# A change to a kernel

A Trainium2 kernel in raw Bass for eight cores. Each change is traced through the code before it is run; then its result is given, and at the end why.

## The inputs

From the reference program:

~~~python
D_MODEL = 1024
BATCH = 32
SEQ = 256
DEPTH = 2
DEC_BATCH = 4
DEC_SEQ = 2048
PAST_LEN = 256
GRID_W = 64
POOL_WIDTH = D_MODEL // 4
POOL_GROUPS = 4
POOL_GROUP_DIM = POOL_WIDTH // POOL_GROUPS
POOL_WINDOWS = (2, 4, 8, 16)
HY_WIDTH = D_MODEL // 4
HY_ORDER = 2
HY_DIRS = 2
HY_BANDS = 16
HY_EMB = 1 + 2 * HY_BANDS
HY_FFN = 64
HY_SHORT = 3
HY_TARGET = 1e-2
HY_FAST = 0.3
HY_SLOW = 1.5
NA_HEAD_DIM = 64
NA_WIDTH = D_MODEL // 2
NA_HEADS = NA_WIDTH // NA_HEAD_DIM
NA_MAX_KH = 8
NA_KW = 16
MIX_WIDTH = POOL_WIDTH + HY_WIDTH + NA_WIDTH
IN_WIDTH = POOL_WIDTH + (HY_ORDER + 1) * HY_WIDTH + 3 * NA_WIDTH
D_FF = 4 * D_MODEL
N_MOD = 6
NORM_EPS = 1e-6
Q_BLOCK = 128
def setup_inputs(seed: int = 0) -> dict:
    key = jax.random.key(seed)
    ks = jax.random.split(key, 32)
    f32 = jnp.float32
    D = D_MODEL
    def nrm(k, shape, scale):
        return scale * jax.random.normal(k, shape, f32)
    return {
        "x_prompt": nrm(ks[0], (BATCH, SEQ, D), 1.0),
        "x_sample": nrm(ks[1], (DEC_BATCH, DEC_SEQ, D), 1.0),
        "cache_k": nrm(ks[2], (DEC_BATCH, DEPTH, PAST_LEN, NA_HEADS, NA_HEAD_DIM), 1.0),
        "cache_v": nrm(ks[3], (DEC_BATCH, DEPTH, PAST_LEN, NA_HEADS, NA_HEAD_DIM), 1.0),
        "c": nrm(ks[4], (DEC_BATCH, D), 1.0),
        "c_ctx": nrm(ks[5], (D,), 1.0),
        "norm1_g": 1.0 + nrm(ks[6], (DEPTH, D), 0.02),
        "norm2_g": 1.0 + nrm(ks[7], (DEPTH, D), 0.02),
        "w_mod": nrm(ks[8], (DEPTH, D, N_MOD * D), 0.5 * D ** -0.5),
        "b_mod": nrm(ks[9], (DEPTH, N_MOD * D), 0.01),
        "w_in": nrm(ks[10], (DEPTH, D, IN_WIDTH), D ** -0.5),
        "pool_w": nrm(ks[11], (DEPTH, POOL_GROUPS, POOL_GROUP_DIM, POOL_GROUP_DIM), POOL_GROUP_DIM ** -0.5),
        "pool_scale": 1.0 + nrm(ks[12], (DEPTH, POOL_WIDTH), 0.1),
        "hy_conv_w": nrm(ks[13], (DEPTH, HY_SHORT, (HY_ORDER + 1) * HY_WIDTH), HY_SHORT ** -0.5),
        "hy_conv_b": nrm(ks[14], (DEPTH, (HY_ORDER + 1) * HY_WIDTH), 0.01),
        "hy_f1_w": nrm(ks[15], (DEPTH, HY_EMB, HY_FFN), 2.0 * HY_EMB ** -0.5),
        "hy_f1_b": nrm(ks[16], (DEPTH, HY_FFN), 0.1),
        "hy_f1_freq": 1.0 + nrm(ks[17], (DEPTH, HY_FFN), 0.1),
        "hy_f2_w": nrm(ks[18], (DEPTH, HY_FFN, HY_FFN), 2.0 * HY_FFN ** -0.5),
        "hy_f2_b": nrm(ks[19], (DEPTH, HY_FFN), 0.1),
        "hy_f2_freq": 1.0 + nrm(ks[20], (DEPTH, HY_FFN), 0.1),
        "hy_f3_w": nrm(ks[21], (DEPTH, HY_FFN, HY_DIRS * HY_ORDER * HY_WIDTH), HY_FFN ** -0.5),
        "hy_bias": nrm(ks[22], (DEPTH, HY_ORDER, HY_WIDTH), 0.1),
        "q_norm_g": 1.0 + nrm(ks[23], (DEPTH, NA_HEAD_DIM), 0.02),
        "k_norm_g": 1.0 + nrm(ks[24], (DEPTH, NA_HEAD_DIM), 0.02),
        "rel_bias": nrm(ks[25], (DEPTH, NA_HEADS, 2 * NA_MAX_KH - 1, 2 * NA_KW - 1), 0.1),
        "w_out": nrm(ks[26], (DEPTH, MIX_WIDTH, D), MIX_WIDTH ** -0.5),
        "w_up": nrm(ks[27], (DEPTH, D, D_FF), D ** -0.5),
        "w_down": nrm(ks[28], (DEPTH, D_FF, D), D_FF ** -0.5),
    }
~~~

## The kernel

This version passes the check below. Parts that the changes do not touch are left out, as marked.

~~~python
import numpy as np
import ml_dtypes
import concourse.bass as bass
import concourse.mybir as mybir
from concourse.bass_utils import run_bass_kernel_spmd
F32 = mybir.dt.float32
BF16 = mybir.dt.bfloat16
ALU = mybir.AluOpType
AF = mybir.ActivationFunctionType
AX = mybir.AxisListType
NPBF = ml_dtypes.bfloat16
D = 1024
NT = 2048
NTILE = 16
NCH = 8
# ... lines 16 to 19 left out
PI_C = 3.14159
MAGIC = 12582912.0
TWO_PI = 6.283185307179586
C_N1G, C_N2G, C_BMOD, C_PSC, C_CW, C_CB, C_HB = 0, 8, 16, 64, 66, 84, 90
PL = 94
C_COND = 2 * PL
C_FLAG = C_COND + 8
C_EPS = C_FLAG + 1
C_TAU0 = C_EPS + 1
C_SGN = C_TAU0 + 16
NV = C_SGN + 1
class Arena:
# ... lines 32 to 53 left out
    def s(self, name, shape, dt):
        t = self._alloc(name, shape, dt, self.cur)
        self.cur += self._bytes(shape, dt)
        assert self.cur <= self.TOP, f"SBUF overflow at {name}: {self.cur}"
        return t
    def reset(self, to=None):
        self.cur = self.persist if to is None else to
    def at(self, name, shape, dt, off):
        return self._alloc(name, shape, dt, off)
    def mark(self):
        return self.cur
# ... lines 65 to 80 left out
    def at(self, n):
        return self.base + n
def build_nc():
# ... lines 84 to 86 left out
    x_in = din("x_in", [NT, D])
# ... lines 88 to 104 left out
    wn_d = din("wn", [128, 16, 128], BF16)
# ... lines 106 to 118 left out
    pe, act, dve, pool, sp = nc.tensor, nc.scalar, nc.vector, nc.gpsimd, nc.sync
    A = Arena(nc)
    psS0 = nc.alloc_psum_tensor("psS0", [128, 1024], F32)
    psS1 = nc.alloc_psum_tensor("psS1", [128, 1024], F32)
    psO = nc.alloc_psum_tensor("psO", [128, 512], F32)
    psG = nc.alloc_psum_tensor("psG", [128, 1024], F32)
    psT = nc.alloc_psum_tensor("psT", [128, 1024], BF16)
    BANKS = [psG[:, 0:512], psG[:, 512:1024], psO[:, :], psS0[:, 0:512], psS0[:, 512:1024],
             psS1[:, 0:512], psS1[:, 512:1024]]
    smallt = A.p("small", [128, NV], F32)
    sfilt = A.p("sfilt", [128, 4], F32)
    silu_c = A.p("silu_c", [128, 8], BF16)
    identb = A.p("identb", [128, 128], BF16)
    identf = A.p("identf", [128, 128], F32)
# ... lines 133 to 135 left out
    nw = A.p("nw", [128, 2, 12], F32)
    PRE_X = A.mark()
    xT = A.p("xT", [128, NCH, NT], F32)
    HT_OFF = A.mark()
    hT = A.p("hT", [128, NCH, NT], BF16)
    WN = A.p("wnext", [128, 8, 768], BF16)
    def sm(col, n=1):
        return smallt[:, col:col + n]
    eps_ap = sm(C_EPS)
    sigs = {}
    def sig(name):
        if name not in sigs:
            sigs[name] = Sig(nc, name)
        return sigs[name]
    def closes(**counts):
        for name, n in counts.items():
            sigs[name].base += n
# ... lines 153 to 166 left out
    sp.dma_start(out=smallt[:, :], in_=small).then_inc(const_ld.h, 16)
    sp.dma_start(out=sfilt[:, :], in_=sfilt_d).then_inc(const_ld.h, 16)
    sp.dma_start(out=identb[:, :], in_=identb_d).then_inc(const_ld.h, 16)
    sp.dma_start(out=identf[:, :], in_=identf_d).then_inc(const_ld.h, 16)
    sp.dma_start(out=onesm[:, :], in_=onesm_d).then_inc(const_ld.h, 16)
# ... lines 172 to 175 left out
    def wsrc(src, r0, r1, c0, c1):
        return src[r0:r1, c0:c1].rearrange("(k p) c -> p k c", p=128)
    wn_ld = sig("wn_ld")
    def pool_prefetch(kind, l, hh=0, parts=(0, 1, 2)):
        if kind == "pool":
            pool.dma_start(out=WN[:, :, 0:256], in_=wsrc(w_in[l], 0, D, 0, 256)).then_inc(wn_ld.h, 16)
            return 1
        if kind == "attn":
            for part in parts:
                c0 = 1024 + part * 512 + hh * 256
                pool.dma_start(out=WN[:, :, part * 256:(part + 1) * 256],
                               in_=wsrc(w_in[l], 0, D, c0, c0 + 256)).then_inc(wn_ld.h, 16)
            return len(parts)
        pool.dma_start(out=WN[:, :, :], in_=wsrc(w_in[l], 0, D, 256, 1024)).then_inc(wn_ld.h, 16)
        return 1
    ada_mm = sig("ada_mm")
    pm = BANKS[6]
    def pe_ada(wmt, j0, ncols, silu_c):
        for jc in range(ncols):
            for k in range(8):
                m = pe.matmul(pm[:, j0 + jc:j0 + jc + 1], lhsT=wmt[:, k, jc * 128:(jc + 1) * 128],
                              rhs=silu_c[:, k:k + 1], start=(k == 0), stop=(k == 7))
        m.then_inc(ada_mm.h, 1)
    NADA = 6
# ... lines 200 to 236 stand in the diff
        wm_ld = [sig("wm_ld0"), sig("wm_ld1")]
# ... lines 238 to 254 stand in the diff
        def sp_prog():
            sp.dma_start(out=zT[:, :], in_=zT_d).then_inc(flt_ld.h, 16)
            for l in range(2):
                sp.dma_start(out=w1[:, l * 64:(l + 1) * 64], in_=f1_w[l]).then_inc(flt_ld.h, 16)
            sp.wait_ge(w2_zero.h, w2_zero.at(1))
# ... lines 260 to 265 stand in the diff
                sp.dma_start(out=ring[n % NR][:, :, :],
                             in_=fwd_d[n % 16].rearrange("p (s f) -> p s f", s=16)).then_inc(fw_ld[n % NR].h, 16)
            def store(n):
                l, j, ri = n // 16, n % 16 // 2, n % 2
                sp.wait_ge(kst_done.h, kst_done.at(2 * n + 2))
                for o in range(2):
# ... lines 272 to 294 stand in the diff
        def pool_prog():
            def slab(sl):
                if sl >= 2:
# ... lines 298 to 314 stand in the diff
                if n >= 2:
                    pool.wait_ge(kh_st[n % 2].h, kh_st[n % 2].at(32 * (n // 2)))
                pool.tensor_tensor(out=kst[n % 2][:, 0, :], in0=ke[:, :], in1=ko[:, :],
                                   op=ALU.add).then_inc(kst_done.h, 1)
                pool.tensor_tensor(out=kst[n % 2][:, 1, :], in0=ke[:, :], in1=ko[:, :],
                                   op=ALU.subtract).then_inc(kst_done.h, 1)
            return n_wn
        def pe_prog():
            def ada(sl):
                if sl == 0:
# ... lines 325 to 340 stand in the diff
                    pe.wait_ge(wnt_ld.h, wnt_ld.at(16))
                if g == 16:
                    pe.wait_ge(rnf_done.h, rnf_done.at(2))
                pe.wait_ge(abs_done.h, abs_done.at(g + 1))
                for cb in range(2):
# ... lines 346 to 351 stand in the diff
                for par in range(2):
                    ev, mm = ((ke_ev, ke_mm), (ko_ev, ko_mm))[par]
                    if n >= 1:
# ... lines 355 to 556 stand in the diff
        n_wn = pool_prog()
        pe_prog()
# ... lines 559 to 565 stand in the diff
                          op=ALU.add).then_inc(mod_sum.h, 1)
        mod_sum.base += 1
    def ada_scale(l, which):
        cg, cs = ((C_N1G, 8), (C_N2G, 32))[which]
        dve.wait_ge(mod_sum.h, mod_sum.base)
        dve.scalar_tensor_tensor(out=modA[:, l, which * 8:(which + 1) * 8], in0=modv[:, l, cs:cs + 8],
                                 scalar=1.0, in1=sm(l * PL + cg, 8), op0=ALU.add, op1=ALU.mult)
    mod_sum = sig("mod_sum")
    sqa_done, sqd_done, ssq_mm, ln_done, rstd_done, xs_done, hn_done = (
        sig("sqa_done"), sig("sqd_done"), sig("ssq_mm"), sig("ln_done"), sig("rstd_done"), sig("xs_done"),
        sig("hn_done"))
    def norm_scratch(where=None):
        o = A.mark() if where is None else where
        rstd = [A.at(f"rstd{i}", [128, 512], F32, o + 2048 * i) for i in range(2)]
        tmpn = [A.at(f"tmpn{i}", [128, 512], F32, o + 4096 + 2048 * i) for i in range(2)]
        if where is None:
            A.reset(o + 8192)
        return rstd, tmpn
    def act_squares(b, ks, ready=None):
        bs = slice(b * 512, (b + 1) * 512)
        for k in ks:
            if ready is not None:
                act.wait_ge(ready[0], ready[1] + k)
            i = act.activation(out=hT[:, k, bs], in_=xT[:, k, bs], func=AF.Square)
        i.then_inc(sqa_done.h, 1)
    def dve_squares(b, ks):
        bs = slice(b * 512, (b + 1) * 512)
        for k in ks:
            i = dve.tensor_tensor(out=hT[:, k, bs], in0=xT[:, k, bs], in1=xT[:, k, bs], op=ALU.mult)
        i.then_inc(sqd_done.h, 1)
    def pe_ssq(b, bank):
        for k in range(8):
            m = pe.matmul(bank, lhsT=onesm[:, :], rhs=hT[:, k, b * 512:(b + 1) * 512], start=(k == 0), stop=(k == 7))
        m.then_inc(ssq_mm.h, 1)
    def act_rstd(b, bank, rstd):
        act.wait_ge(ssq_mm.h, ssq_mm.at(b + 1))
        if b >= 2:
            act.wait_ge(xs_done.h, xs_done.at(8 * (b - 1)))
        act.activation(out=rstd[b % 2][:, :], in_=bank, func=AF.Ln, bias=eps_ap).then_inc(ln_done.h, 1)
        act.wait_ge(ln_done.h, ln_done.at(b + 1))
        act.activation(out=rstd[b % 2][:, :], in_=rstd[b % 2][:, :], func=AF.Exp, scale=-0.5).then_inc(rstd_done.h, 1)
    def dve_scale(l, which, b, rstd, tmpn):
        bs = slice(b * 512, (b + 1) * 512)
        dve.wait_ge(rstd_done.h, rstd_done.at(b + 1))
        for k in range(8):
            n = b * 8 + k
            if n >= 2:
                dve.wait_ge(hn_done.h, hn_done.at(n - 1))
            dve.scalar_tensor_tensor(out=tmpn[n % 2][:, :], in0=xT[:, k, bs],
                                     scalar=modA[:, l, which * 8 + k:which * 8 + k + 1], in1=rstd[b % 2][:, :],
                                     op0=ALU.mult, op1=ALU.mult).then_inc(xs_done.h, 1)
    def act_shift(l, which, b, k, tmpn):
        n = b * 8 + k
        c = 24 * which + k
        act.wait_ge(xs_done.h, xs_done.at(n + 1))
        act.activation(out=hT[:, k, b * 512:(b + 1) * 512], in_=tmpn[n % 2][:, :], func=AF.Identity,
                       bias=modv[:, l, c:c + 1]).then_inc(hn_done.h, 1)
    def norm_closes(n_sqd):
        closes(sqa_done=4, sqd_done=n_sqd, ssq_mm=4, ln_done=4, rstd_done=4, xs_done=32, hn_done=32)
# ... lines 625 to 640 left out
    def dve_wout(l, gate_col):
        for n in range(32):
            dc, b = n // 4, n % 4
            bs = slice(b * 512, (b + 1) * 512)
# ... lines 645 to 654 left out
    def sp_attn_tables(l, hh, tables):
        ebt, _, gkrow, gtmp = tables
        sp.dma_start(out=gkrow[:, :], in_=gqk[l, :, 512:768]).then_inc(sig("gk_ld").h, 16)
        sp.dma_start(out=gtmp[:, :], in_=gcol[l]).then_inc(sig("gt_ld").h, 16)
# ... lines 659 to 665 left out
    def pool_phase(l):
# ... lines 667 to 729 left out
        def act_prog():
# ... lines 731 to 738 left out
            for n in range(8):
                b, gp = n // 2, n % 2
                act.wait_ge(yp_mm.h, yp_mm.at(n + 1))
                act.activation(out=ypT[:, gp, b * 512:(b + 1) * 512], in_=BANKS[n % 4], func=AF.Identity,
                               scale=sm(lo + C_PSC + gp)).then_inc(yp_ev.h, 1)
# ... lines 744 to 758 left out
        closes(apool_ld=16, wblk_zero=1, wblk_ld=64, pup_mm=16, pup_ev0=8, pup_ev1=8, band_mm=16, band_ev0=8,
               band_ev1=8, yp_mm=8, yp_ev=8, wn_ld=16 * n_wn)
        stage_barrier()
        return ypT, tables
    def attn_phase(l, hh, ypT, tables):
# ... lines 764 to 790 left out
        def bc64(t, first, n, width):
            a_ = t[:, :]
# ... lines 793 to 817 left out
        def pool_qkv():
# ... lines 819 to 823 left out
            def half(q):
# ... lines 825 to 844 left out
        def pe_qkv():
# ... lines 846 to 868 left out
            def tr(i):
# ... lines 870 to 874 left out
                for c in range(2):
                    m = pe.transpose(out=QTB[:, c * 128:(c + 1) * 128], in_=qkb[i % 3][:, c * 128:(c + 1) * 128],
                                     identity=identb[:, :])
# ... lines 878 to 897 left out
        def act_qkv():
# ... lines 899 to 905 left out
            def kt(i):
# ... lines 907 to 909 left out
                act.activation(out=KT[:, :, i * 128:(i + 1) * 128],
                               in_=KTB.rearrange("p (c t) -> p c t", c=2), func=AF.Identity,
                               scale=gprod[:, 0:1]).then_inc(kt_done.h, 1)
# ... lines 913 to 984 left out
        closes(ebt_ld0=16, ebt_ld1=16, ebt_ld2=16, ebt_ld3=16, gk_ld=16, gt_ld=16, kc_ld=16, vc_ld=16, kc_tr=1,
               kct_done=2, qk_mm=16, v_mm=16, gprod_done=1, v_ev=16, va_done=16, ss_done=16, rs_done=16,
               sq_done=16, qkb_done=16, knr_done=16, kn_done=16, q_tr=16, k_tr=16, qt_done=16, kt_done=16,
               v_st0=96, v_st1=80, v_st2=80, k_st0=96, k_st1=80, k_st2=80, ln_ss=16, eb_exp=16, ada_mm=NHALF)
        for s_ in wm_ld:
# ... lines 990 to 1130 left out
        closes(kz_zero=6, kz_done=80, sc_mm=80, sc_exp=80, bm_done=64, pv_mm=64, rcp_done=16, yt_done=16)
# ... lines 1132 to 1168 left out
        closes(y_tr=8, y_ev0=4, y_ev1=4)
# ... lines 1170 to 1173 left out
    def hyena_phase(l, ynaT):
# ... lines 1175 to 1183 left out
        sp.dma_start(out=tab[:, 0, :, :], in_=tab_d[0].rearrange("p (a m) -> p a m", a=8)).then_inc(tab_ld.h, 16)
        sp.dma_start(out=tab[:, 1, :, :], in_=tab_d[1].rearrange("p (a m) -> p a m", a=8)).then_inc(tab_ld.h, 16)
        mark = A.mark()
# ... lines 1187 to 1234 left out
        closes(hu_mm=24, hu_ev=48, cv_step=18, cv_done=6)
# ... lines 1236 to 1255 left out
        EB = [BANKS[0], BANKS[1], BANKS[2], psT[:, :].bitcast(F32)]
        OB = [BANKS[3], BANKS[4], BANKS[5], BANKS[6]]
# ... lines 1258 to 1264 left out
        u_done = sig("u_done")
# ... lines 1266 to 1279 left out
            def filters(o, j):
                n = o * 8 + j
                if n >= NKB:
                    sp.wait_ge(uv_done.h, uv_done.at(n - NKB + 1))
                sp.dma_start(out=kb[n % NKB][:, :, :, :],
                             in_=khat[l, o, j].rearrange("p (s r c) -> p s r c", s=2, r=2)
                             ).then_inc(kb_ld[n % NKB].h, 16)
# ... lines 1287 to 1379 left out
        def dve_fft():
            def gate_sum(o, par, n):
                cc, tb = n // 2, n % 2
                G = o * 8 + par * 4 + n
# ... lines 1384 to 1387 left out
            for o in range(2):
# ... lines 1389 to 1425 left out
                for n in range(4):
                    G = o * 8 + n
# ... lines 1428 to 1466 left out
        closes(z_tr=16, z_ev0=8, z_ev1=8, f_mm=16, od_ev=16, xpm_done=16, u_done=16, uv_done=16, y_done=16, pm_done=32,
               ie_mm=16, io_mm=32, gst_done=16, ze_new=8, zo_new=8)
# ... lines 1469 to 1481 left out
        rstd, tmpn = norm_scratch()
# ... lines 1483 to 1488 left out
        QB = [BANKS[4], BANKS[5]]
# ... lines 1490 to 1519 left out
            def slab(q):
                if q >= 2:
                    pool.wait_ge(ada_mm.h, ada_mm.at(q - 1))
                pool.dma_start(out=wms[q % 2][:, :, :],
                               in_=wsrc(w_mod[l + 1], 0, D, q * 512, (q + 1) * 512)).then_inc(wms_ld[q % 2].h, 16)
# ... lines 1525 to 1557 left out
            def ada(q):
                if q == 6:
                    pe.wait_ge(mod_sum.h, mod_sum.at(1))
                pe.wait_ge(wms_ld[q % 2].h, wms_ld[q % 2].at(16 * (q // 2 + 1)))
                pe_ada(wms[q % 2], q * 4, 4, silu_c)
            def ssq(b, nth_norm):
                pe.wait_ge(sqa_done.h, sqa_done.at(nth_norm * 4 + b + 1))
                if b >= 2:
                    pe.wait_ge(ln_done.h, ln_done.at(nth_norm * 4 + b - 1))
                elif nth_norm:
                    pe.wait_ge(ln_done.h, ln_done.at(b + 3))
                pe_ssq(b, QB[b % 2])
# ... lines 1570 to 1624 left out
            def squares(b):
                act_squares(b, range(8), (x_upd.h, x_upd.at(8 * b + 1)))
# ... lines 1627 to 1705 left out
        closes(up_mm=128, relu_done=128, act_done=128, dn_mm=128, xm_upd=128, wn_ld=16 * n_wn, ada_mm=NSLAB,
               wo_mm=32, x_upd=32)
        for s_ in wms_ld:
# ... lines 1709 to 1784 left out
    decay = np.exp(-t * deltas[None, :]).astype(np.float32)
# ... lines 1786 to 1789 left out
    wn = (pos < L).astype(np.float32).reshape(16, 128).T
    wn = np.repeat(wn[:, :, None], 128, axis=2)
    tau0 = (pos % L != 0).astype(np.float32).reshape(16, 128).T
    return zT, np.ascontiguousarray(dec), np.ascontiguousarray(wn), np.ascontiguousarray(tau0)
def _pool_consts(L, nblk):
    T = L * nblk
    out = np.zeros((128, 4, 3, 4, 128), np.float32)
    tl = np.arange(L)
    for g, wd in enumerate((2, 4, 8, 16)):
# ... lines 1799 to 1843 left out
        zT, dec, wn, tau0 = _hyena_consts(L, nblk)
# ... lines 1845 to 1931 left out
~~~

## The check

Each version is built for the chip and then run in the instruction-level simulator with its race detector on. The run must end, and the outputs must be finite and agree with the reference within bounds. A version can fail by a data race, a semaphore race, a deadlock, NaN or inf, wrong values, a read of memory that it has not written, or a refusal by the build. The simulator fills memory that was never written with NaN and refuses most reads of bytes that still belong to an earlier tile.

## Change 1, to the kernel above

~~~diff
--- before.py
+++ after.py
@@ -200,37 +200,38 @@
     def prologue():
         X0 = PRE_X
         A.reset()
-        adt = [A.at("ad0", [128, 2, 16, 512], BF16, X0), A.s("ad1", [128, 2, 16, 512], BF16)]
+        adt = [A.at("ad0", [128, 2, 16, 512], BF16, HT_OFF), A.s("ad1", [128, 2, 16, 512], BF16)]
+        tmp = A.at("tmp", [128, NT], F32, HT_OFF)
+        h1 = A.at("h1", [128, NT], F32, HT_OFF + 8192)
+        NKD = 4
+        kdr = [A.at(f"kdr{i}", [128, 1024], BF16, X0 + 2048 * i) for i in range(NKD)]
+        absk = [A.at(f"absk{i}", [128, 1024], BF16, X0 + 8192 + 2048 * i) for i in range(2)]
+        wn = A.at("wn", [128, 16, 128], BF16, X0 + 12288)
+        rnf = A.at("rnf", [128, 1024], F32, X0 + 16384)
+        wab = [A.at(f"wab{i}", [128, 512], F32, X0 + 20480 + 2048 * i) for i in range(2)]
+        w3 = [A.at(f"w3{i}", [128, 1024], BF16, X0 + 24576 + 2048 * i) for i in range(2)]
+        h2m = A.at("h2m", [128, 1024], BF16, X0 + 28672)
         decay = A.at("decay", [128, 16, 256], F32, X0 + 32768)
         zT = A.at("zT", [33, NT], F32, X0 + 49152)
-        wn = A.at("wn", [128, 16, 128], BF16, X0 + 49152)
         pre = A.at("pre", [128, NT], F32, X0 + 57344)
-        absk = [A.at(f"absk{i}", [128, 1024], BF16, X0 + 57344 + 2048 * i) for i in range(2)]
-        u12 = [A.at(f"u12{i}", [128, 2, 512], BF16, X0 + 57344 + 4096 + 2048 * i) for i in range(2)]
-        tmp = A.at("tmp", [128, NT], F32, HT_OFF)
-        h1 = A.at("h1", [128, NT], F32, HT_OFF + 8192)
-        kd = A.at("kd", [128, 16, 1024], BF16, HT_OFF)
-        NR = 5
+        ws = [[A.at(f"ws{l}_{i}", [128, 512], BF16, X0 + 49152 + 5120 * l + 1024 * i) for i in range(5)]
+              for l in range(2)]
+        NR, NX = 5, 3
         ring = [A.s(f"fw{i}", [128, 16, 128], BF16) for i in range(NR)]
         rstd, tmpn = norm_scratch(A.mark())
         wm = [A.s(f"wm{i}", [128, 8, 512], BF16) for i in range(2)]
-        rnf_off = A.mark()
-        rnf = A.s("rnf", [128, 1024], F32)
-        rn = A.s("rn", [128, 4, 512], BF16)
+        xst = [A.s(f"xst{i}", [128, D], F32) for i in range(NX)]
         ke = A.s("ke", [128, 512], F32)
         ko = A.s("ko", [128, 512], F32)
         kst = [A.s(f"kst{i}", [128, 2, 512], F32) for i in range(2)]
-        h2_off = A.mark()
         h2 = A.s("h2", [128, NT], BF16)
-        xst = [A.at("xst0", [128, D], F32, rnf_off), A.at("xst1", [128, D], F32, h2_off)]
-        w3 = [A.s(f"w3{i}", [128, 1024], BF16) for i in range(2)]
         w1 = A.s("w1", [33, 128], F32)
         w2 = A.s("w2", [128, 128], F32)
         sigm = A.s("sigm", [128, 8], F32)
-        fb = A.s("fb", [128, 2], F32)
-        SB = [BANKS[0], BANKS[1]]
+        fb = A.s("fb", [128, 5], F32)
+        SB = [BANKS[0], BANKS[1], BANKS[2], BANKS[3]]
         EB, OB = BANKS[0], BANKS[1]
-        KB = [BANKS[4], BANKS[5]]
+        KB = [BANKS[3], BANKS[4], BANKS[5]]
         NB = [BANKS[2], psT[:, :].bitcast(F32)]
         XB = [BANKS[3], BANKS[4]]
         QB = [BANKS[2], BANKS[5]]
@@ -238,17 +239,23 @@
         flt_ld, w3_ld, wnt_ld, dec_ld = sig("flt_ld"), sig("w3_ld"), sig("wnt_ld"), sig("dec_ld")
         fw_ld = [sig(f"fw_ld{i}") for i in range(NR)]
         kh_st = [sig("kh_st0"), sig("kh_st1")]
-        x_ld = [sig(f"x_ld{i}") for i in range(2)]
+        x_ld = [sig(f"x_ld{i}") for i in range(NX)]
         sg_done, silu_done, w2_zero, w3_zero = sig("sg_done"), sig("silu_done"), sig("w2_zero"), sig("w3_zero")
         sine_mm, sine_pre, sine_dve, sine_red, h_done = (
             sig("sine_mm"), sig("sine_pre"), sig("sine_dve"), sig("sine_red"), sig("h_done"))
         fb_done, kd_mm, kd_ev, abs_done, kn_mm = (
             sig("fb_done"), sig("kd_mm"), sig("kd_ev"), sig("abs_done"), sig("kn_mm"))
-        rnf_done, rn_done, u_done, ad_done, ad_sub = (
+        rnf_done, rn_done, wab_done, wpm_done, wfb_done = (
             sig("rnf_done"), sig("rn_done"), sig("u_done"), sig("ad_done"), sig("ad_sub"))
+        hm_copy, hm_done = sig("hm_copy"), sig("hm_done")
         ke_mm, ko_mm, ke_ev, ko_ev, kst_done, mod_done = (
             sig("ke_mm"), sig("ko_mm"), sig("ke_ev"), sig("ko_ev"), sig("kst_done"), sig("mod_done"))
         x_tr, x_ev0, x_ev1 = sig("x_tr"), sig("x_ev0"), sig("x_ev1")
+        def first(l, t, half):
+            return 2 * (l * 16 + t) + half
+        def second(l, t, half):
+            return 64 + first(l, t, half)
+        X_AT = 4
         def tokens(tile):
             a_ = h2[:, 256 * (tile % 8) + tile // 8:256 * (tile % 8) + tile // 8 + 1]
             return bass.AP(tensor=a_.tensor, offset=a_.offset, ap=[[a_.ap[0][0], 128], [2, 128]])
@@ -260,6 +267,7 @@
             for l in range(2):
                 sp.dma_start(out=w2[l * 64:(l + 1) * 64, l * 64:(l + 1) * 64], in_=f2_w[l]).then_inc(flt_ld.h, 16)
             sp.dma_start(out=decay[:, :, :], in_=decay_d).then_inc(dec_ld.h, 16)
+            sp.dma_start(out=wn[:, :, :], in_=wn_d).then_inc(wnt_ld.h, 16)
             def table(n):
                 if n >= NR:
                     sp.wait_ge(ko_mm.h, ko_mm.at(n - NR + 1))
@@ -272,23 +280,18 @@
                     sp.dma_start(out=khat[l, o, j].rearrange("p (s r c) -> p s r c", s=2, r=2)[:, :, ri, :],
                                  in_=kst[n % 2][:, :, o * 256:(o + 1) * 256]).then_inc(kh_st[n % 2].h, 16)
             def x_tile(i):
-                if i == 0:
-                    sp.wait_ge(ad_done.h, ad_done.at(32))
-                if i >= 2:
-                    sp.wait_ge(x_tr.h, x_tr.at(2 * (i - 1)))
-                sp.dma_start(out=xst[i % 2][:, :], in_=x_in[i * 128:(i + 1) * 128, :]).then_inc(x_ld[i % 2].h, 16)
+                if i >= NX:
+                    sp.wait_ge(x_tr.h, x_tr.at(2 * (i - NX + 1)))
+                sp.dma_start(out=xst[i % NX][:, :], in_=x_in[i * 128:(i + 1) * 128, :]).then_inc(x_ld[i % NX].h, 16)
             for n in range(NR):
                 table(n)
-            sp.wait_ge(sine_mm.h, sine_mm.at(4))
-            sp.dma_start(out=wn[:, :, :], in_=wn_d).then_inc(wnt_ld.h, 16)
             for n in range(32):
                 if n + NR < 32:
                     table(n + NR)
                 if n >= 1:
                     store(n - 1)
-                if 15 <= n < 23:
-                    x_tile(2 * (n - 15))
-                    x_tile(2 * (n - 15) + 1)
+                if 0 <= n + 2 - X_AT < 16:
+                    x_tile(n + 2 - X_AT)
             store(31)
             for i in range(2):
                 sp.wait_ge(kh_st[i].h, kh_st[i].at(16 * 32))
@@ -298,17 +301,15 @@
                     pool.wait_ge(ada_mm.h, ada_mm.at(sl - 1))
                 pool.dma_start(out=wm[sl % 2][:, :, :],
                                in_=wsrc(w_mod[0], 0, D, sl * 512, (sl + 1) * 512)).then_inc(wm_ld[sl % 2].h, 16)
-            slab(0)
+            pool.wait_ge(w3_zero.h, w3_zero.at(2))
             for l in range(2):
                 pool.dma_start(out=w3[l][l * 64:(l + 1) * 64, :], in_=f3_w[l]).then_inc(w3_ld.h, 16)
+            pool.wait_ge(dec_ld.h, dec_ld.at(16))
+            slab(0)
             slab(1)
             n_wn = pool_prefetch("pool", 0) + pool_prefetch("attn", 0, 0, (1, 2))
             for sl in range(2, NADA):
                 slab(sl)
-            for t in range(16):
-                pool.wait_ge(u_done.h, u_done.at(t + 1))
-                pool.tensor_tensor(out=adt[0][:, 1, t, :], in0=u12[t % 2][:, 0, :], in1=u12[t % 2][:, 1, :],
-                                   op=ALU.subtract).then_inc(ad_sub.h, 1)
             for n in range(32):
                 pool.wait_ge(ke_ev.h, ke_ev.at(n + 1))
                 pool.wait_ge(ko_ev.h, ko_ev.at(n + 1))
@@ -325,16 +326,19 @@
                     pe.wait_ge(silu_done.h, silu_done.at(1))
                 pe.wait_ge(wm_ld[sl % 2].h, wm_ld[sl % 2].at(16 * (sl // 2 + 1)))
                 pe_ada(wm[sl % 2], sl * 4, 4, silu_c)
+            def bank_free(m):
+                if m >= 3:
+                    pe.wait_ge(kd_ev.h, kd_ev.at(m - 2))
+                return KB[m % 3]
             def taps(l, t):
-                g = l * 16 + t
-                if g == 0:
+                if l == 0 and t == 0:
                     pe.wait_ge(w3_ld.h, w3_ld.at(32))
-                    pe.wait_ge(w3_zero.h, w3_zero.at(2))
-                    pe.wait_ge(h_done.h, h_done.at(2))
+                if l == 0:
+                    pe.wait_ge(h_done.h, h_done.at(4 + t % 8 // 2 + 1))
                 for cb in range(2):
-                    if g >= 1:
-                        pe.wait_ge(kd_ev.h, kd_ev.at(2 * g - 1 + cb))
-                    pe.matmul(KB[cb], lhsT=tokens(t), rhs=w3[l][:, cb * 512:(cb + 1) * 512], start=True, stop=True).then_inc(kd_mm.h, 1)
+                    bank = bank_free(first(l, t, cb))
+                    pe.matmul(bank, lhsT=tokens(t), rhs=w3[l][:, cb * 512:(cb + 1) * 512], start=True,
+                              stop=True).then_inc(kd_mm.h, 1)
             def norm(l, t):
                 g = l * 16 + t
                 if g == 0:
@@ -346,6 +350,22 @@
                     m = pe.matmul(NB[cb], lhsT=wn[:, t, :], rhs=absk[g % 2][:, cb * 512:(cb + 1) * 512],
                                   start=(t == 0), stop=(t == 15))
                 m.then_inc(kn_mm.h, 1)
+            def normed_taps(l, t):
+                wf, wb, wbn, wp, wd = ws[l]
+                if t == 0:
+                    pe.wait_ge(hm_done.h, hm_done.at(2))
+                    pe.wait_ge(wfb_done.h, wfb_done.at(3 * l + 3))
+                if t == 8:
+                    pe.wait_ge(wpm_done.h, wpm_done.at(2 * l + 2))
+                for half in range(2):
+                    bank = bank_free(second(l, t, half))
+                    if t < 8:
+                        pe.matmul(bank, lhsT=tokens(t), rhs=wf[:, :], start=True, stop=False)
+                        m = pe.matmul(bank, lhsT=h2m[:, t * 128:(t + 1) * 128], rhs=(wb, wbn)[half][:, :],
+                                      start=False, stop=True)
+                    else:
+                        m = pe.matmul(bank, lhsT=tokens(t), rhs=(wp, wd)[half][:, :], start=True, stop=True)
+                    m.then_inc(kd_mm.h, 1)
             def filters(n):
                 l, jt = n // 16, n % 16
                 pe.wait_ge(fw_ld[n % NR].h, fw_ld[n % NR].at(16 * (n // NR + 1)))
@@ -355,202 +375,232 @@
                         pe.wait_ge(ev.h, ev.at(n))
                     for s_ in range(8):
                         if jt == 0:
-                            pe.wait_ge(ad_done.h, ad_done.at(l * 16 + par * 8 + s_ + 1))
-                        elif n == 1:
-                            pe.wait_ge(ad_sub.h, ad_sub.at(par * 8 + s_ + 1))
+                            pe.wait_ge(kd_ev.h, kd_ev.at(second(l, par * 8 + s_, 1) + 1))
                         m = pe.matmul((EB, OB)[par], lhsT=ring[n % NR][:, par * 8 + s_, :],
                                       rhs=adt[l][:, jt % 2, par * 8 + s_, :], start=(s_ == 0), stop=(s_ == 7))
                     m.then_inc(mm.h, 1)
             def x_tile(i):
-                pe.wait_ge(x_ld[i % 2].h, x_ld[i % 2].at(16 * (i // 2 + 1)))
+                pe.wait_ge(x_ld[i % NX].h, x_ld[i % NX].at(16 * (i // NX + 1)))
                 for hb in range(2):
                     if i >= 1:
                         pe.wait_ge((x_ev0, x_ev1)[hb].h, (x_ev0, x_ev1)[hb].at(i))
+                    else:
+                        pe.wait_ge(kd_ev.h, kd_ev.at(128))
                     for kk in range(4):
                         k = hb * 4 + kk
                         m = pe.transpose(out=XB[hb][:, kk * 128:(kk + 1) * 128],
-                                         in_=xst[i % 2][:, k * 128:(k + 1) * 128], identity=identf[:, :])
+                                         in_=xst[i % NX][:, k * 128:(k + 1) * 128], identity=identf[:, :])
                     m.then_inc(x_tr.h, 1)
+            def ssq(b):
+                pe.wait_ge(sqd_done.h, sqd_done.at(2 * b + 2))
+                if b >= 2:
+                    pe.wait_ge(ln_done.h, ln_done.at(b - 1))
+                pe_ssq(b, QB[b % 2])
             pe.wait_ge(flt_ld.h, flt_ld.at(80))
             for li, (wmat, kdim, src) in enumerate(((w1, 33, zT), (w2, 128, h1))):
                 for b in range(4):
                     n = li * 4 + b
-                    if n >= 2:
-                        pe.wait_ge(sine_pre.h, sine_pre.at(n - 1))
-                    if li == 1 and b == 0:
-                        pe.wait_ge(h_done.h, h_done.at(1))
-                    pe.matmul(SB[b % 2], lhsT=wmat[0:kdim, :], rhs=src[0:kdim, b * 512:(b + 1) * 512], start=True,
+                    if li == 1:
+                        pe.wait_ge(sine_pre.h, sine_pre.at(b + 1))
+                        pe.wait_ge(h_done.h, h_done.at(b + 1))
+                    pe.matmul(SB[b], lhsT=wmat[0:kdim, :], rhs=src[0:kdim, b * 512:(b + 1) * 512], start=True,
                               stop=True).then_inc(sine_mm.h, 1)
-                if li == 0:
-                    ada(0)
+            pe.wait_ge(sine_pre.h, sine_pre.at(8))
             taps(0, 0)
+            for g in range(32):
+                if g + 1 < 32:
+                    taps((g + 1) // 16, (g + 1) % 16)
+                if g >= 1:
+                    norm((g - 1) // 16, (g - 1) % 16)
+                if g in (11, 27):
+                    ada(g // 16)
+            norm(1, 15)
             for t in range(16):
-                if t + 1 < 16:
-                    taps(0, t + 1)
-                if t >= 1:
-                    norm(0, t - 1)
-                if t % 4 == 1:
-                    ada(1 + t // 4)
-            norm(0, 15)
-            ada(5)
-            for n in range(16):
+                normed_taps(0, t)
+            ada(2)
+            for n in range(32):
                 filters(n)
-                if n < 8:
-                    for t in (2 * n, 2 * n + 1):
-                        taps(1, t)
-                        if t >= 2:
-                            norm(1, t - 2)
-                elif n == 8:
-                    norm(1, 14)
-                    norm(1, 15)
-            for n in range(16, 32):
-                filters(n)
-                if n < 24:
-                    x_tile(2 * (n - 16))
-                    x_tile(2 * (n - 16) + 1)
-                if n >= 20 and n % 2 == 1 and n <= 27:
-                    b = (n - 21) // 2
-                    pe.wait_ge(sqa_done.h, sqa_done.at(b + 1))
-                    pe.wait_ge(sqd_done.h, sqd_done.at(b + 1))
-                    if b >= 2:
-                        pe.wait_ge(ln_done.h, ln_done.at(b - 1))
-                    pe_ssq(b, QB[b % 2])
+                if n < 4:
+                    for t in range(4 * n, 4 * n + 4):
+                        normed_taps(1, t)
+                if n in (1, 4, 8):
+                    ada(3 + (1, 4, 8).index(n))
+                if 0 <= n - X_AT < 16:
+                    x_tile(n - X_AT)
+                if n in (18, 19, 21, 22):
+                    ssq((18, 19, 21, 22).index(n))
         def act_prog():
             act.activation(out=sigm[:, :], in_=sm(C_COND, 8), func=AF.Sigmoid).then_inc(sg_done.h, 1)
-            for li, dst in enumerate((h1, h2)):
-                act.wait_ge(sine_red.h, sine_red.at(li + 1))
-                act.activation(out=dst[:, :], in_=tmp[:, :], func=AF.Sin).then_inc(h_done.h, 1)
+            act.wait_ge(fb_done.h, fb_done.at(4))
+            def sine(n):
+                li, b = n // 4, n % 4
+                bs = slice(b * 512, (b + 1) * 512)
+                act.wait_ge(sine_red.h, sine_red.at(n + 1))
+                act.activation(out=(h1, h2)[li][:, bs], in_=tmp[:, bs], func=AF.Sin,
+                               scale=-2.0 * PI_C).then_inc(h_done.h, 1)
+            for n in range(8):
+                li, b = n // 4, n % 4
+                act.wait_ge(sine_mm.h, sine_mm.at(n + 1))
+                if li == 1:
+                    act.wait_ge(sine_red.h, sine_red.at(b + 1))
+                act.activation(out=pre[:, b * 512:(b + 1) * 512], in_=SB[b], func=AF.Identity,
+                               scale=fb[:, 2 * li:2 * li + 1], bias=fb[:, 2 * li + 1:2 * li + 2]
+                               ).then_inc(sine_pre.h, 1)
+                if n >= 1:
+                    sine(n - 1)
+            sine(7)
             def absolute(g):
                 act.wait_ge(kd_ev.h, kd_ev.at(2 * g + 2))
                 if g >= 2:
                     act.wait_ge(kn_mm.h, kn_mm.at(g - 1))
-                act.activation(out=absk[g % 2][:, :], in_=kd[:, g % 16, :], func=AF.Abs).then_inc(abs_done.h, 1)
-            def scale(l):
-                act.wait_ge(rnf_done.h, rnf_done.at(3 * l + 3))
-                act.copy(out=rn[:, 0, :], in_=rnf[:, 0:512]).then_inc(rn_done.h, 1)
-                for v in range(2):
-                    act.activation(out=rn[:, 1 + v, :], in_=rnf[:, 512:1024], func=AF.Identity,
-                                   scale=sm(C_TAU0 + v)).then_inc(rn_done.h, 1)
-                act.copy(out=rn[:, 3, :], in_=rnf[:, 512:1024]).then_inc(rn_done.h, 1)
-            def filters(n):
+                act.activation(out=absk[g % 2][:, :], in_=kdr[g % NKD][:, :], func=AF.Abs).then_inc(abs_done.h, 1)
+            def over(l):
+                act.wait_ge(kn_mm.h, kn_mm.at(16 * (l + 1)))
+                if l == 1:
+                    act.wait_ge(wab_done.h, wab_done.at(2))
+                for cb in range(2):
+                    act.activation(out=rnf[:, cb * 512:(cb + 1) * 512], in_=NB[cb], func=AF.Ln,
+                                   bias=eps_ap).then_inc(rnf_done.h, 1)
+                act.wait_ge(rnf_done.h, rnf_done.at(2 * l + 2))
+                act.activation(out=rnf[:, :], in_=rnf[:, :], func=AF.Exp, scale=-1.0).then_inc(rn_done.h, 1)
+            def weights(l):
+                act.wait_ge(wab_done.h, wab_done.at(2 * l + 2))
+                for i in range(3):
+                    act.activation(out=ws[l][i][:, :], in_=wab[min(i, 1)][:, :], func=AF.Identity,
+                                   scale=(1.0, 1.0, -1.0)[i]).then_inc(wfb_done.h, 1)
+            def even_tokens():
+                a_ = h2[:, 0:1]
+                act.wait_ge(h_done.h, h_done.at(8))
+                act.copy(out=h2m[:, :], in_=bass.AP(tensor=a_.tensor, offset=a_.offset,
+                                                    ap=[[a_.ap[0][0], 128], [2, 1024]])).then_inc(hm_copy.h, 1)
+            for g in range(32):
+                absolute(g)
+                if g == 15:
+                    over(0)
+                if g == 25:
+                    weights(0)
+                if g == 28:
+                    even_tokens()
+            over(1)
+            weights(1)
+            for n in range(32):
                 if n >= 1:
                     act.wait_ge(kst_done.h, kst_done.at(2 * n))
                 act.wait_ge(ke_mm.h, ke_mm.at(n + 1))
                 act.copy(out=ke[:, :], in_=EB).then_inc(ke_ev.h, 1)
                 act.wait_ge(ko_mm.h, ko_mm.at(n + 1))
                 act.copy(out=ko[:, :], in_=OB).then_inc(ko_ev.h, 1)
-            for t in range(16):
-                absolute(t)
-            scale(0)
-            for n in range(16):
-                filters(n)
-                if n < 8:
-                    for t in (2 * n, 2 * n + 1):
-                        absolute(16 + t)
-                elif n == 8:
-                    scale(1)
-            for n in range(16, 32):
-                filters(n)
-                if n in (18, 20, 22, 24):
-                    b = (n - 18) // 2
-                    act.wait_ge(x_ev0.h, x_ev0.at(4 * b + 4))
-                    act.wait_ge(x_ev1.h, x_ev1.at(4 * b + 4))
-                    act_squares(b, range(0, 8, 2))
-                if n in (22, 24, 26, 28):
-                    b = (n - 22) // 2
+                if n in (19, 20, 23, 24):
+                    b = (19, 20, 23, 24).index(n)
                     act_rstd(b, QB[b % 2], rstd)
-                if n in (24, 26, 28, 30):
-                    for k in range(8):
-                        act_shift(0, 0, (n - 24) // 2, k, tmpn)
+                if 21 <= n < 29:
+                    for k in range(4):
+                        act_shift(0, 0, (n - 21) // 2, (n - 21) % 2 * 4 + k, tmpn)
         def dve_prog():
             dve.memset(w2[:, :], 0.0).then_inc(w2_zero.h, 1)
             for l in range(2):
                 dve.memset(w3[l][(1 - l) * 64:(2 - l) * 64, :], 0.0).then_inc(w3_zero.h, 1)
+            for li in range(2):
+                dve.tensor_scalar(out=fb[:, 2 * li:2 * li + 1], in0=sfilt[:, 2 * li + 1:2 * li + 2],
+                                  scalar1=1.0 / TWO_PI, scalar2=None, op0=ALU.mult).then_inc(fb_done.h, 1)
+            dve.wait_ge(fb_done.h, fb_done.at(2))
+            for li in range(2):
+                dve.tensor_tensor(out=fb[:, 2 * li + 1:2 * li + 2], in0=sfilt[:, 2 * li:2 * li + 1],
+                                  in1=fb[:, 2 * li:2 * li + 1], op=ALU.mult).then_inc(fb_done.h, 1)
+            dve.tensor_scalar(out=fb[:, 4:5], in0=sm(C_FLAG), scalar1=-1.0, scalar2=1.0, op0=ALU.mult,
+                              op1=ALU.add).then_inc(fb_done.h, 1)
             dve.wait_ge(sg_done.h, sg_done.at(1))
             dve.tensor_tensor(out=silu_c[:, :], in0=sigm[:, :], in1=sm(C_COND, 8),
                               op=ALU.mult).then_inc(silu_done.h, 1)
-            for li in range(2):
-                dve.tensor_tensor(out=fb[:, li:li + 1], in0=sfilt[:, 2 * li:2 * li + 1],
-                                  in1=sfilt[:, 2 * li + 1:2 * li + 2], op=ALU.mult).then_inc(fb_done.h, 1)
-            dve.wait_ge(fb_done.h, fb_done.at(2))
-            for li in range(2):
-                for b in range(4):
-                    dve.wait_ge(sine_mm.h, sine_mm.at(li * 4 + b + 1))
-                    dve.tensor_scalar(out=pre[:, b * 512:(b + 1) * 512], in0=SB[b % 2],
-                                      scalar1=sfilt[:, 2 * li + 1:2 * li + 2], scalar2=fb[:, li:li + 1],
-                                      op0=ALU.mult, op1=ALU.add).then_inc(sine_pre.h, 1)
-                dve.wait_ge(sine_pre.h, sine_pre.at(4 * li + 4))
-                if li == 1:
-                    dve.wait_ge(h_done.h, h_done.at(1))
-                dve.tensor_scalar(out=tmp[:, :], in0=pre[:, :], scalar1=1.0 / TWO_PI, scalar2=MAGIC,
-                                  op0=ALU.mult, op1=ALU.add).then_inc(sine_dve.h, 1)
-                dve.wait_ge(sine_dve.h, sine_dve.at(3 * li + 1))
-                dve.tensor_scalar(out=tmp[:, :], in0=tmp[:, :], scalar1=MAGIC, scalar2=-TWO_PI,
-                                  op0=ALU.subtract, op1=ALU.mult).then_inc(sine_dve.h, 1)
-                dve.wait_ge(sine_dve.h, sine_dve.at(3 * li + 2))
-                dve.tensor_tensor(out=tmp[:, :], in0=tmp[:, :], in1=pre[:, :],
-                                  op=ALU.add).then_inc(sine_dve.h, 1)
-                dve.wait_ge(sine_dve.h, sine_dve.at(3 * li + 3))
-                dve.tensor_scalar(out=tmp[:, :], in0=tmp[:, :], scalar1=PI_C, scalar2=-PI_C, op0=ALU.min,
-                                  op1=ALU.max).then_inc(sine_red.h, 1)
-            dve.wait_ge(h_done.h, h_done.at(2))
+            for n in range(8):
+                bs = slice(n % 4 * 512, (n % 4 + 1) * 512)
+                dve.wait_ge(sine_pre.h, sine_pre.at(n + 1))
+                if n >= 4:
+                    dve.wait_ge(h_done.h, h_done.at(n - 3))
+                dve.tensor_scalar(out=tmp[:, bs], in0=pre[:, bs], scalar1=MAGIC, scalar2=None,
+                                  op0=ALU.add).then_inc(sine_dve.h, 1)
+                dve.wait_ge(sine_dve.h, sine_dve.at(n + 1))
+                dve.scalar_tensor_tensor(out=tmp[:, bs], in0=tmp[:, bs], scalar=MAGIC, in1=pre[:, bs],
+                                         op0=ALU.subtract, op1=ALU.subtract).then_inc(sine_red.h, 1)
+            def decayed(out, m, t):
+                dcy = decay[:, t, :]
+                dve.wait_ge(kd_mm.h, kd_mm.at(m + 1))
+                dve.tensor_tensor(out=out.rearrange("p (h c) -> p h c", h=2),
+                                  in0=KB[m % 3].rearrange("p (h c) -> p h c", h=2),
+                                  in1=bass.AP(tensor=dcy.tensor, offset=dcy.offset,
+                                              ap=[[dcy.ap[0][0], 128], [0, 2], [1, 256]]),
+                                  op=ALU.mult).then_inc(kd_ev.h, 1)
+            def weights(l):
+                dve.wait_ge(rn_done.h, rn_done.at(l + 1))
+                if l == 1:
+                    dve.wait_ge(wfb_done.h, wfb_done.at(3))
+                    dve.wait_ge(wpm_done.h, wpm_done.at(2))
+                for i in range(2):
+                    dve.tensor_tensor(out=wab[i][:, :], in0=w3[l][:, i * 512:(i + 1) * 512],
+                                      in1=rnf[:, i * 512:(i + 1) * 512], op=ALU.mult).then_inc(wab_done.h, 1)
+                dve.wait_ge(wab_done.h, wab_done.at(2 * l + 2))
+                for i, op in enumerate((ALU.add, ALU.subtract)):
+                    dve.tensor_tensor(out=ws[l][3 + i][:, :], in0=wab[0][:, :], in1=wab[1][:, :],
+                                      op=op).then_inc(wpm_done.h, 1)
+            def masked_tokens():
+                dve.wait_ge(fb_done.h, fb_done.at(5))
+                dve.wait_ge(hm_copy.h, hm_copy.at(1))
+                dve.memset(h2m[:, 0:1], 0.0).then_inc(hm_done.h, 1)
+                a_ = h2m[:, 128:129]
+                others = bass.AP(tensor=a_.tensor, offset=a_.offset, ap=[[a_.ap[0][0], 128], [128, 7], [1, 1]])
+                dve.tensor_scalar(out=others, in0=others, scalar1=fb[:, 4:5], scalar2=None,
+                                  op0=ALU.mult).then_inc(hm_done.h, 1)
             dve.wait_ge(dec_ld.h, dec_ld.at(16))
+            for g in range(32):
+                if g >= NKD:
+                    dve.wait_ge(abs_done.h, abs_done.at(g - NKD + 1))
+                for cb in range(2):
+                    decayed(kdr[g % NKD][:, cb * 512:(cb + 1) * 512], 2 * g + cb, g % 16)
+                if g == 23:
+                    weights(0)
+            masked_tokens()
             for l in range(2):
                 for t in range(16):
-                    g = l * 16 + t
-                    for cb in range(2):
-                        dve.wait_ge(kd_mm.h, kd_mm.at(2 * g + cb + 1))
-                        dcy = decay[:, t, :]
-                        dcy_b = bass.AP(tensor=dcy.tensor, offset=dcy.offset,
-                                        ap=[[dcy.ap[0][0], 128], [0, 2], [1, 256]])
-                        dve.tensor_tensor(
-                            out=kd[:, t, cb * 512:(cb + 1) * 512].rearrange("p (h c) -> p h c", h=2),
-                            in0=KB[cb].rearrange("p (h c) -> p h c", h=2), in1=dcy_b,
-                            op=ALU.mult).then_inc(kd_ev.h, 1)
-                dve.wait_ge(kn_mm.h, kn_mm.at(16 * (l + 1)))
-                if l == 1:
-                    dve.wait_ge(rn_done.h, rn_done.at(4))
-                for cb in range(2):
-                    dve.tensor_scalar(out=rnf[:, cb * 512:(cb + 1) * 512], in0=NB[cb], scalar1=1e-6,
-                                      scalar2=None, op0=ALU.add).then_inc(rnf_done.h, 1)
-                dve.wait_ge(rnf_done.h, rnf_done.at(3 * l + 2))
-                dve.reciprocal(out=rnf[:, :], in_=rnf[:, :]).then_inc(rnf_done.h, 1)
-                for t in range(16):
-                    v = 1 if t == 0 else (2 if t < 8 else 3)
-                    u = u12[t % 2]
-                    if t in (0, 1, 8):
-                        dve.wait_ge(rn_done.h, rn_done.at(4 * l + v + 1))
-                    if l == 0 and t >= 2:
-                        dve.wait_ge(ad_sub.h, ad_sub.at(t - 1))
-                    dve.tensor_tensor(out=u[:, :, :], in0=kd[:, t, :].rearrange("p (h c) -> p h c", h=2),
-                                      in1=rn[:, 0:v + 1:v, :], op=ALU.mult).then_inc(u_done.h, 1)
-                    dve.wait_ge(u_done.h, u_done.at(l * 16 + t + 1))
-                    m = dve.tensor_tensor(out=adt[l][:, 0, t, :], in0=u[:, 0, :], in1=u[:, 1, :], op=ALU.add)
-                    if l == 1:
-                        m = dve.tensor_tensor(out=adt[l][:, 1, t, :], in0=u[:, 0, :], in1=u[:, 1, :],
-                                              op=ALU.subtract)
-                    m.then_inc(ad_done.h, 1)
+                    for half in range(2):
+                        decayed(adt[l][:, half, t, :], second(l, t, half), t)
+                    if l == 0 and t == 10:
+                        weights(1)
+            for l in range(2):
+                for which, tap in enumerate((0, 2)):
+                    dve.tensor_scalar(out=nw[:, l, which * 6:(which + 1) * 6],
+                                      in0=sm(l * PL + C_CW + tap * 6, 6), scalar1=sm(C_FLAG), scalar2=-1.0,
+                                      op0=ALU.mult, op1=ALU.mult)
+            def x_tile(i):
+                for hb in range(2):
+                    dve.wait_ge(x_tr.h, x_tr.at(2 * i + hb + 1))
+                    dve.tensor_copy(out=xT[:, 4 * hb:4 * hb + 4, i * 128:(i + 1) * 128],
+                                    in_=XB[hb].rearrange("p (k t) -> p k t", k=4)
+                                    ).then_inc((x_ev0, x_ev1)[hb].h, 1)
+            def squares(b, half):
+                dve_squares(b, range(4 * half, 4 * half + 4))
+            for i in range(8):
+                x_tile(i)
             dve.wait_ge(ada_mm.h, ada_mm.at(NADA))
             dve.tensor_tensor(out=modv[:, 0, 0:24], in0=pm[:, 0:24], in1=sm(C_BMOD, 24),
                               op=ALU.add).then_inc(mod_done.h, 1)
             dve.wait_ge(mod_done.h, mod_done.at(1))
             dve.scalar_tensor_tensor(out=modA[:, 0, 0:8], in0=modv[:, 0, 8:16], scalar=1.0,
                                      in1=sm(C_N1G, 8), op0=ALU.add, op1=ALU.mult)
-            for l in range(2):
-                for which, tap in enumerate((0, 2)):
-                    dve.tensor_scalar(out=nw[:, l, which * 6:(which + 1) * 6],
-                                      in0=sm(l * PL + C_CW + tap * 6, 6), scalar1=sm(C_FLAG), scalar2=-1.0,
-                                      op0=ALU.mult, op1=ALU.mult)
+            for i in range(8, 13):
+                x_tile(i)
             dve.wait_ge(ko_mm.h, ko_mm.at(16))
-            for b in range(4):
-                for i in range(4 * b, 4 * b + 4):
-                    for hb in range(2):
-                        dve.wait_ge(x_tr.h, x_tr.at(2 * i + hb + 1))
-                        dve.tensor_copy(out=xT[:, 4 * hb:4 * hb + 4, i * 128:(i + 1) * 128],
-                                        in_=XB[hb].rearrange("p (k t) -> p k t", k=4)
-                                        ).then_inc((x_ev0, x_ev1)[hb].h, 1)
-                dve.wait_ge(x_ev1.h, x_ev1.at(4 * b + 4))
-                dve_squares(b, range(1, 8, 2))
+            dve.wait_ge(x_ev1.h, x_ev1.at(13))
+            squares(0, 0)
+            x_tile(13)
+            squares(0, 1)
+            squares(1, 0)
+            x_tile(14)
+            squares(1, 1)
+            x_tile(15)
+            dve.wait_ge(x_ev1.h, x_ev1.at(16))
+            for b in (2, 3):
+                squares(b, 0)
+                squares(b, 1)
             for b in range(4):
                 dve_scale(0, 0, b, rstd, tmpn)
         sp_prog()
@@ -559,7 +609,7 @@
         act_prog()
         dve_prog()
         closes(wm_ld0=16 * NADA // 2, wm_ld1=16 * NADA // 2, x_tr=32, x_ev0=16, x_ev1=16, flt_ld=80, w3_ld=32, wnt_ld=16, dec_ld=16, ada_mm=NADA, wn_ld=16 * n_wn)
-        norm_closes(4)
+        norm_closes(8)
         stage_barrier()
     def ada_rest(l, j0, j1):
         dve.tensor_tensor(out=modv[:, l, j0:j1], in0=pm[:, j0:j1], in1=sm(l * PL + C_BMOD + j0, j1 - j0),
~~~

### Trace

1. Hunks in order.
- Buffers: `adt[0]` moves to HT_OFF. `kdr`, `absk`, `wn`, `rnf`, `wab`, `w3`, `h2m`, `decay`, `zT`, `pre`, `ws` lie in X0..X0+65536 (later xT). `xst` becomes three own slots, `fb` five columns, `SB` four banks, `KB` BANKS[3..5].
- Semaphores: `x_ld` x3, new `hm_copy`, `hm_done`; `wab_done`, `wpm_done`, `wfb_done` reuse old names. `first` and `second` index the kd groups.
- SP: `wn` loads early, x tiles start at n=2.
- Pool: w3 after `w3_zero`, slab(0) after `dec_ld`, subtraction loop removed.
- PE: `bank_free`, `normed_taps`, new places for ada, x tiles, ssq.
- ACT: sine affine, Ln/Exp reciprocal, `weights`, `even_tokens`, new places for `act_rstd` and `act_shift`.
- DVE: sine in eight blocks, `decayed`, `weights`, `masked_tokens`, x copies, all squares.
- `norm_closes(8)`.

2. Space. Removed from scratch: rnf 4096, rn 4096, w3 4096. Added: three xst of 4096, which is 12288. Net 0, plus at most 12 bytes for `fb`. TOP is not printed; the growth is tiny.

3. Do the X0 buffers overlap while live? kdr 0..8192, absk to 12288, wn to 16384, rnf to 20480, wab to 24576, w3 to 28672, h2m to 30720, decay 32768..49152, zT to 57344, pre to 65536. `ws` covers 49152..59392, over zT and the first 2048 bytes of pre. Its first write follows `rn_done` or `wab_done`, which follow `kn_mm` 16, and so all taps(0), which waited on `h_done` 8. The last read of pre precedes `sine_red` 8, which precedes `h_done` 8. No overlap in time. tmp and h1 end before adt[0] is written by the same chain.

4. Sine loop. ACT writes pre block n and then runs `sine(n - 1)`. At n=4 it waits `sine_mm` 5; PE needs `sine_pre` 1 and `h_done` 1, and sine(0) ran at n=1. At n=7 `sine_mm` 8 needs `h_done` 4, given by sine(3) at n=4. The rewrite of pre waits `sine_red.at(b + 1)`, that of tmp waits `h_done.at(n - 3)`. Value: tmp is round(p) - p, times -2*PI_C, a sine argument within ±3.14159. `fb` holds freq/2pi and b*freq/2pi. Both match the old formula.

5. Kd ring. m=3 waits `kd_ev` 1, freeing KB[0]; m=64 waits 62; m=127 waits 125. DVE evacuates in the same order with `kd_mm.at(m + 1)`. kdr slot reuse at g=4 waits `abs_done` 1; at g=31, 28. SB[3] is KB[0], closed by `pe.wait_ge(sine_pre.h, sine_pre.at(8))`. NB reuse at g=16 waits `rnf_done` 2, the two Ln reads.

6. Is anything circular around the weights? DVE after g=23 waits `rn_done` 1; ACT gives it after absolute(15), needing `kn_mm` 16, issued by PE at g=16, before any tap held by g=23. ACT `weights(0)` at g=25 waits `wab_done` 2, already issued by then. DVE `weights(1)` waits `rn_done` 2 from `over(1)`, which needs `kn_mm` 32, issued before `normed_taps(0, 0)`. It also waits `wfb_done` 3 and `wpm_done` 2 before wab is rewritten. No circle.

7. Algebra of the second pass. For t<8 the groups are tokens*wf + h2m*wb and tokens*wf + h2m*(-wb); for t>=8 the weights are wf+wb and wf-wb. h2m column 128t+j is token 256t+2j, the same as `tokens(t)`. Column 0 is zeroed, columns 128..896 are scaled by 1-flag. That plays the role of tau0; the flag's definition is left out. Each PSUM group opens with start=True and the next matmul adds, as the Trainium skill's PSUM page prescribes for `first_mm`.

8. x tiles over X0. The first transpose waits `kd_ev.at(128)`, so decay, w3, ws and h2m have had their last reads before DVE copies into xT. SP at n=2 loads tile 0, PE transposes it at n=4. SP tile 3 waits `x_tr` 2. Tile 15 is transposed at n=19. Reuse of XB waits `x_ev0`/`x_ev1` at i.

9. Ada and squares. Slab 5 waits `ada_mm` 4, met at n=1; only then does the pool reach kst 0, which ACT needs at its n=1 for PE's filters(2). PE passes filters(1) and ada(3) first, so that closes. DVE waits `ada_mm` 6 after tile 7; ada(5) is at n=8. Squares overwrite adt[0] only after `ko_mm` 16. ssq(0) at n=18 needs `sqd_done` 2, after DVE tile 13, transposed at n=17. ssq(1) at n=19 and ssq(2) at n=21 also have their feeders.

10. Norm tail on ACT. Is every wait of `act_rstd` fed by work placed earlier on that queue? The body runs `act_rstd` first for n in (19, 20, 23, 24), then for `21 <= n < 29` four shifts of block (n-21)//2. So:
- n=21: shifts b=0, k 0..3, `hn_done` 4.
- n=22: b=0, k 4..7, `hn_done` 8.
- n=23: `act_rstd(2)` waits `xs_done` 8. DVE index 7 waits `hn_done.at(6)`, already met. Then b=1, k 0..3 gives `hn_done` 12.
- n=24: `act_rstd(3)` waits `ssq_mm` 4 (PE n=22, needing `ln_done` 2 from n=20, met) and `xs_done.at(8 * (b - 1))`, that is 16.

11. Can `xs_done` reach 16 there? In `dve_scale`, `if n >= 2: dve.wait_ge(hn_done.h, hn_done.at(n - 1))`. Index 13 waits 12: met, `xs_done` is 14. Index 14 waits `hn_done` 13. Thirteen comes only from `act_shift` of b=1, k=4, which stands after `act_rstd(3)` in the same pass n=24. The skill's pages give ACT a strict FIFO queue, so the shift cannot overtake the wait. DVE is held at index 14, ACT at `xs_done` 16: each needs the other.

12. Could another increment free it? `xs_done` is incremented only in `dve_scale`, `hn_done` only in `act_shift`. tmpn has two slots, so DVE can run at most two ahead: 12+2 is 14, short of 16. The old placement ran rstd(3) at n=28, after all b=1 shifts at n=26, so the removed schedule satisfied the wait. No timing changes the count.

13. The rest of the tail: PE filters(25) needs `ke_ev` 25, already issued at ACT's n=24 copies, then filters(26) stalls on `ke_ev` 26. SP and pool stall behind. `norm_closes(8)` agrees with eight square increments.

14. Weighing. Races and values traced in steps 3 to 9 close on printed lines; the flag's meaning is unseen. The ACT/DVE circle at n=24 holds on every schedule, in the prologue, before any output. The forecast is a deadlock.

Verdict before the run: it deadlocks (chance of passing: 3 in 100).

### Result

The version deadlocked.

~~~text
DeadlockException: Deadlock detected!
simulate(): machine quiescent with 5 timeline(s) still parked — deadlock:
  Core 0: DVE waits for ACT, ACT waits for DVE.
  Core 0: DVE is stuck at I-2840 (EventSemaphore, just before kernel.py:664): hn_done (Sem111) is 12 and must be >= 13. ACT I-2281 (Activation, kernel.py:671) would add 1, but comes 5 instructions after I-2276, where ACT is stuck; 115 more instructions would add to it.
  Core 0: ACT is stuck at I-2276 (EventSemaphore, just before kernel.py:654): xs_done (Sem110) is 14 and must be >= 16. DVE I-2841 (TensorScalarPtr, kernel.py:664) would add 1, but comes 1 instruction after I-2840, where DVE is stuck; 113 more instructions would add to it.
  Core 0: PE is stuck at I-1848 (EventSemaphore, just before kernel.py:379): ke_ev (Sem154) is 25 and must be >= 26. ACT I-2290 (TensorCopy, kernel.py:490) would add 1, but comes 14 instructions after I-2276, where ACT is stuck; 6 more instructions would add to it.
  Core 0: PL is stuck at I-451 (EventSemaphore, just before kernel.py:318): ke_ev (Sem154) is 25 and must be >= 26. ACT I-2290 (TensorCopy, kernel.py:490) would add 1, but comes 14 instructions after I-2276, where ACT is stuck; 6 more instructions would add to it.
  Core 0: SP is stuck at I-286 (EventSemaphore, just before kernel.py:274): ko_mm (Sem153) is 26 and must be >= 27. PE I-1865 (Matmult, kernel.py:379) would add 1, but comes 17 instructions after I-1848, where PE is stuck; 5 more instructions would add to it.
~~~

## Trying a fix

Steps 10 to 12 found it: ACT's stop at xs_done 14, needing 16, is act_rstd(3) at n=24; DVE's stop at hn_done 12, needing 13, is dve_scale index 14. The listed n=24 is the slip. Moving rstd(3) to n=25 puts block 1's last four shifts first.

~~~diff
--- before.py
+++ after.py
@@ -491,6 +491,6 @@
                 act.wait_ge(ko_mm.h, ko_mm.at(n + 1))
                 act.copy(out=ko[:, :], in_=OB).then_inc(ko_ev.h, 1)
-                if n in (19, 20, 23, 24):
-                    b = (19, 20, 23, 24).index(n)
+                if n in (19, 20, 23, 25):
+                    b = (19, 20, 23, 25).index(n)
                     act_rstd(b, QB[b % 2], rstd)
                 if 21 <= n < 29:
~~~

Before n=25 all block 1 shifts stand on ACT, so hn_done reaches 16 and xs_done 16 needs only 14. Block 2 shifts use rstd(2) from n=23; block 3 shifts begin at n=27, after rstd(3). PE's ssq waits need only ln_done 2. No buffer or count changes. What remains is a fault in later phases or values that the deadlock hid, such as the reused u_done. Chance of passing: 85 in 100.

The patched version deadlocked.

~~~text
DeadlockException: Deadlock detected!
simulate(): machine quiescent with 5 timeline(s) still parked — deadlock:
  Core 0: PE waits for ACT, ACT waits for PE.
  Core 0: PE is stuck at I-11110 (EventSemaphore, just before kernel.py:648): sqa_done (Sem105) is 2 and must be >= 5. ACT I-14075 (Activation, kernel.py:639) would add 1, but comes 35 instructions after I-14040, where ACT is stuck; 9 more instructions would add to it.
  Core 0: ACT is stuck at I-14040 (EventSemaphore, just before kernel.py:654): ssq_mm (Sem107) is 4 and must be >= 5. PE I-11118 (Matmult, kernel.py:648) would add 1, but comes 8 instructions after I-11110, where PE is stuck; 11 more instructions would add to it.
[cut]
~~~

### A second try, on top of the first

The first circle is gone; a second fault that it hid shows. PE's stop, at a later phase's first ssq, needs sqa_done 5, while ACT has given 2; ACT's stop is act_rstd(0), needing ssq_mm 5, that is base 4 plus 1. ssq_mm's 4 real increments from the prologue match its base. sqa_done's do not: the change removed all act_squares from the prologue, yet norm_closes still adds sqa_done=4, so at(1) asks for 5 instead of 1. Four increments are missing, and ACT's next squares likely stand behind act_rstd(0). The change corrected only the sqd_done total, to 8. The repair gives norm_closes a second count, 4 by default and 0 from the prologue, so other callers keep their totals. The message is cut after the PE and ACT lines.

~~~diff
--- before.py
+++ after.py
@@ -610,5 +610,5 @@
         dve_prog()
         closes(wm_ld0=16 * NADA // 2, wm_ld1=16 * NADA // 2, x_tr=32, x_ev0=16, x_ev1=16, flt_ld=80, w3_ld=32, wnt_ld=16, dec_ld=16, ada_mm=NADA, wn_ld=16 * n_wn)
-        norm_closes(8)
+        norm_closes(8, 0)
         stage_barrier()
     def ada_rest(l, j0, j1):
@@ -671,6 +671,6 @@
         act.activation(out=hT[:, k, b * 512:(b + 1) * 512], in_=tmpn[n % 2][:, :], func=AF.Identity,
                        bias=modv[:, l, c:c + 1]).then_inc(hn_done.h, 1)
-    def norm_closes(n_sqd):
-        closes(sqa_done=4, sqd_done=n_sqd, ssq_mm=4, ln_done=4, rstd_done=4, xs_done=32, hn_done=32)
+    def norm_closes(n_sqd, n_sqa=4):
+        closes(sqa_done=n_sqa, sqd_done=n_sqd, ssq_mm=4, ln_done=4, rstd_done=4, xs_done=32, hn_done=32)
     wo_ld, wo_mm, x_upd = sig("wo_ld"), sig("wo_mm"), sig("x_upd")
     def wout_load(l, wo, rows):
~~~

With base 0, the later ssq(0) waits for sqa_done 1, which ACT has given, so ssq_mm 5 follows. The prologue's other closed totals match its loops: 8 sqd_done, 4 each of ssq_mm, ln_done and rstd_done, 32 each of xs_done and hn_done. The main risk is the second layer or the output values, not reached so far, and u_done, which now carries 4 prologue increments where 32 stood before. Chance of passing: 86 in 100.

The patched version passed the check.

The run confirms both hunks together; it tested the `n_sqa` hunk only on top of the moved `act_rstd(3)`, and the patched version was not run on a chip. The patch cures both faults. It gives up one pass of lead for `act_rstd(3)`, which still precedes block 3's shifts at n=27. That other callers of `norm_closes` need the default 4 was a guess at left-out lines, and the pass bears it out for the inputs tested.

## Why change 1 failed

The rule comes from the printed waits: with two `tmpn` slots, DVE may lead ACT's shifts by two at most. `act_rstd(b)` for b >= 2 waits for `xs_done` 8(b - 1), whose last increment needs `hn_done` 8(b - 1) - 2. So it must stand behind the first six shifts of block b - 2. The Trainium skill's PSUM page calls the ScalarE and VectorE queues strict FIFO, so a chip would hang too. Before the change, b=3 came at n=28, behind block 1's last shifts at n=26.

The second rule is that, for a name that a later phase waits on again through `at`, `closes` must leave the base no higher than the increments issued so far. `at(n)` returns `self.base + n`, so too large a base makes every later wait on that name ask for too much. Four prologue calls of `act_squares` had kept `sqa_done=4` true. A chip counts the same way and would hang there as well.

The trace in hindsight. The forecast of a deadlock was right, and steps 10 to 12 decided it. Step 13 is false where it says "`norm_closes(8)` agrees with eight square increments": that holds for `sqd_done` only, and the call also closes `sqa_done=4`, for which the changed prologue makes 0 increments. The second run showed the deadlock that follows from it. Step 14's doubt about the flag is settled for the test inputs by the patched version, which keeps that algebra. Step 2 left TOP unprinted; the first message shows that the build got past it.

To carry over. When work is re-spaced across two in-order queues joined by a two-slot buffer, count what each queue has issued before every wait, and check that the awaited count needs nothing queued behind it. When producers of a semaphore are removed, check every count that a shared closing helper adds, not just its argument.
